# A change to a kernel

A Trainium2 kernel in raw Bass. Each change is traced through the code before it is run; then its result is given, and at the end why.

## The inputs

From the reference program:

~~~python
D_MODEL = 1024
BATCH = 1
SEQ = 512
DEPTH = 1
DEC_BATCH = 8
DEC_SEQ = 4
PAST_LEN = 4096
PAGE_SIZE = 128
MIX_WIDTH = D_MODEL
HGRN_WIDTH = MIX_WIDTH // 2
HGRN_HEADS = 4
HGRN_HEAD_DIM = HGRN_WIDTH // HGRN_HEADS
HGRN_KEY_DIM = 128
HGRN_KEY_WIDTH = HGRN_HEADS * HGRN_KEY_DIM
CONV_DIM = MIX_WIDTH - HGRN_WIDTH
CONV_GROUPS = 8
CONV_K = 3
IN_SIZES = [HGRN_KEY_WIDTH, HGRN_KEY_WIDTH, HGRN_WIDTH, HGRN_WIDTH,
            CONV_DIM, CONV_DIM, CONV_DIM]
N_IN = sum(IN_SIZES)
N_EXPERTS = 16
N_EXPERT_GROUPS = 4
EXPERTS_PER_GROUP = N_EXPERTS // N_EXPERT_GROUPS
TOP_K = 2
EXPERT_FF = 512
CHUNK = 64
ALPHA = (2 * DEPTH) ** 0.25
BETA = (8 * DEPTH) ** -0.25
LN_EPS = 1e-5
RMS_EPS = 1e-6
kernel_name = "hgrn2_shortconv_parallel_moe_decoder_step"
_drawn_inputs = setup_inputs
def setup_inputs(seed: int = 0) -> dict:
    key = jax.random.key(seed)
    ks = jax.random.split(key, 20)
    nrm = jax.random.normal
    f32 = jnp.float32
    return {
        "x_prompt": nrm(ks[0], (BATCH, SEQ, D_MODEL), f32),
        "x_sample": nrm(ks[1], (DEC_BATCH, DEC_SEQ, D_MODEL), f32),
        "state_hgrn": 0.5 * nrm(ks[2], (DEPTH, DEC_BATCH, HGRN_HEADS, HGRN_KEY_DIM, HGRN_HEAD_DIM), f32),
        "state_conv": nrm(ks[3], (DEPTH, DEC_BATCH, CONV_K - 1, CONV_DIM), f32),
        "w_in": nrm(ks[4], (DEPTH, D_MODEL, N_IN), f32) * D_MODEL ** -0.5,
        "w_out": nrm(ks[5], (DEPTH, MIX_WIDTH, D_MODEL), f32) * (MIX_WIDTH ** -0.5 * BETA),
        "lower_bounds": nrm(ks[6], (DEPTH, HGRN_KEY_WIDTH), f32),
        "hgrn_norm_g": 1.0 + 0.02 * nrm(ks[7], (DEPTH, HGRN_WIDTH), f32),
        "conv_w": nrm(ks[8], (DEPTH, CONV_K, CONV_DIM), f32) * CONV_K ** -0.5,
        "conv_norm_g": 1.0 + 0.02 * nrm(ks[9], (DEPTH, CONV_DIM), f32),
        "ln1_g": 1.0 + 0.02 * nrm(ks[10], (DEPTH, D_MODEL), f32),
        "ln1_b": 0.02 * nrm(ks[11], (DEPTH, D_MODEL), f32),
        "ln2_g": 1.0 + 0.02 * nrm(ks[12], (DEPTH, D_MODEL), f32),
        "ln2_b": 0.02 * nrm(ks[13], (DEPTH, D_MODEL), f32),
        "w_router": nrm(ks[14], (D_MODEL, N_EXPERTS), f32) * D_MODEL ** -0.5,
        "router_bias": 0.01 * nrm(ks[15], (N_EXPERTS,), f32),
        "w_gate": nrm(ks[16], (DEPTH, N_EXPERTS, D_MODEL, EXPERT_FF), f32) * D_MODEL ** -0.5,
        "w_up": nrm(ks[17], (DEPTH, N_EXPERTS, D_MODEL, EXPERT_FF), f32) * D_MODEL ** -0.5,
        "w_down": nrm(ks[18], (DEPTH, N_EXPERTS, EXPERT_FF, D_MODEL), f32) * (EXPERT_FF ** -0.5 * BETA),
    }
def setup_inputs(seed=0):
    import zlib
    import numpy as np
    out = dict(_drawn_inputs(seed))
    spreads = {}
    factors = {'ln2_g': 8.329, 'ln2_b': 7.927, 'router_bias': 3.388, 'hgrn_norm_g': 4.1}
    for name, (base, spread) in spreads.items():
        noise = np.random.default_rng([zlib.crc32(name.encode()), seed]).standard_normal(out[name].shape)
        drawn = base * np.exp(spread * noise) if base else spread * noise
        out[name] = __import__('jax').numpy.asarray(drawn.astype(out[name].dtype))
    for name, factor in factors.items():
        out[name] = (out[name] * factor).astype(out[name].dtype)
    return out
~~~

## The kernel

This version passes the check below. Parts that the changes do not touch are left out, as marked.

~~~python
from contextlib import ExitStack
import numpy as np
import concourse.bass as bass
from concourse import mybir
F32 = mybir.dt.float32
F32R = mybir.dt.float32r
U8 = mybir.dt.uint8
I32 = mybir.dt.int32
U32 = mybir.dt.uint32
ALU = mybir.AluOpType
ACT = mybir.ActivationFunctionType
AX = mybir.AxisListType.X
P = 128
D = 1024
KT = D // P
SEQ, DB, DS = 512, 8, 4
NS = DB * DS
T = SEQ + NS
HT = T // 2
NTT = (T + P - 1) // P
H = 4
NC = SEQ // P
LEVELS = 7
SLEVELS = 2
CW = 256
N_IN = 3584
NCH = N_IN // CW
NWO = D // CW
# ... lines 29 to 36 left out
ORDER = [("f", 2), ("f", 3), ("q", 0), ("q", 1), ("v", 4), ("v", 5), ("gc", 10), ("gc", 11),
         ("cx", 12), ("cx", 13), ("gb", 8), ("gb", 9), ("g", 6), ("g", 7)]
TOKEN_MAJOR = ("v", "g")
def out_tiles():
    out = []
    for o, (kind, _) in enumerate(ORDER):
        out += [(kind, o, j) for j in range(NTT if kind in TOKEN_MAJOR else CW // P)]
# ... lines 44 to 48 left out
C_ID, C_TRI, C_ONE, C_SEL, C_RST, C_SM = 0, 128, 256, 384, 416, 416 + T
C_QM = C_SM + 90
C_IO = C_QM + DB * NS
C_N = C_IO + P
SM_E16, SM_G4, SM_VAL, SM_SEQ, SM_TOK, SM_BLK = 0, 16, 20, 25, 33, 38
def constants():
    p = np.arange(P)
    c = np.zeros((P, C_N), np.float32)
    c[:, C_ID:C_ID + P] = np.eye(P)
    c[:, C_TRI:C_TRI + P] = p[:, None] < p[None, :]
# ... lines 59 to 61 left out
    t = np.arange(T)
    c[:, C_RST:C_RST + T] = np.where(t < SEQ, t % P != 0, (t - SEQ) % DS != 0)
# ... lines 64 to 69 left out
    s[:, SM_VAL:SM_VAL + NTT] = (np.arange(NTT)[None, :] * P + p[:, None]) < T
# ... lines 71 to 78 left out
def build(nc, a):
    ctx = ExitStack()
    def sem(name):
        return ctx.enter_context(nc.semaphore(name))
    with ctx:
        x1_dram = nc.dram_tensor("x1_by_token", (T, D), F32, kind="Internal").ap()
# ... lines 85 to 87 left out
        RA = ctx.enter_context(nc.sbuf_tensor("RA", [P, 68 * 256], F32R))
# ... lines 89 to 92 left out
        bank = [ctx.enter_context(nc.psum_tensor(f"bank{i}", [P, 512], F32)) for i in range(8)]
        def fa(off, n):
            return FA[:, off:off + n]
        const = fa(0, C_N)
        ident, tri = const[:, C_ID:C_ID + P], const[:, C_TRI:C_TRI + P]
        ones = const[:, C_ONE:C_ONE + P]
        groups = const[:, C_SEL:C_SEL + 32].rearrange("p (j g) -> p j g", j=4)
        reset = const[:, C_RST:C_RST + T]
        groups_t = const[0:8, C_RST:C_RST + 4 * P].rearrange("p (j c) -> p j c", j=4)
        small = const[:, C_SM:C_SM + 90]
        o_small = C_N
        params = fa(o_small, 88)
# ... lines 105 to 108 left out
        K = 256
        raw = [fa(8 * K + 2048 * i, 2048) for i in range(6)]
        raw += [fa(68 * K, 2048), fa(68 * K + 2 * H * T, 2048)]
        s0 = fa(32 * K, 4096).rearrange("p (b h v) -> p b h v", b=DB, h=H)
        A0 = 48 * K
        xn = fa(A0, NTT * D).rearrange("p (t n) -> p t n", t=NTT)
# ... lines 115 to 117 left out
        heads = lambda off: fa(off, H * T).rearrange("p (h t) -> p h t", h=H)
        q, k, b = heads(Q0), heads(Q0 + H * T), heads(Q0 + 2 * H * T)
        Z0 = Q0 + 3 * H * T
        z = heads(Z0)
        yc = heads(Z0)
        E0 = Z0 + H * T
        ex = [heads(E0), heads(E0 + H * T)]
        AT0 = E0 + 2 * H * T
# ... lines 126 to 129 left out
        sq = heads(U0)
# ... lines 131 to 134 left out
        k_tok = fa(E0 + H * T, H * NC * P).rearrange("p (h c k) -> p h c k", h=H, c=NC)
        state = fa(E0, NC * H * P).rearrange("p (c h v) -> p c h v", c=NC, h=H)
        k_tok_s = fa(Q0 + H * T, 512).rearrange("p (h k) -> p h k", h=H)
        v_msk = fa(Q0 + H * T + 512, DB * P).rearrange("p (b v) -> p b v", b=DB)
        h_gain = fa(Q0 + H * T + 1536, 512)
        B0 = Q0 + 2 * H * T
# ... lines 141 to 143 left out
        r_conv = fa(B0 + 1024, T)[0:8, :]
        xr = fa(E0, NTT * D).rearrange("p (t n) -> p t n", t=NTT)
        ln = fa(Q0, 4 * D).rearrange("p (i n) -> p i n", i=4)
        x1T = [fa(U0, 2 * D).rearrange("p (k t) -> p k t", k=KT),
               fa(B0, 2 * D).rearrange("p (k t) -> p k t", k=KT),
               fa(Z0 + 1024, KT * NS).rearrange("p (k t) -> p k t", k=KT)]
# ... lines 150 to 152 left out
        lg = fa(Z0 + 1024 + KT * NS, T)[0:E, :]
        xg = [fa(56 * K, D), fa(60 * K, D)]
        wr = fa(Z0, KT * E).rearrange("p (k e) -> p k e", k=KT)
        silu_g, hbuf = fa(64 * K, 512), fa(66 * K, 512)
        ysb = [fa(U0, D), fa(U0 + D, D)]
        y_a, y_b = fa(8 * K, NTT * D).rearrange("p (t n) -> p t n", t=NTT), \
            fa(28 * K, NTT * D).rearrange("p (t n) -> p t n", t=NTT)
        split = [[RA[:, (8 * (2 * s + w)) * K:(8 * (2 * s + w) + 8) * K] for w in range(2)] for s in range(3)]
        xT = [RA[:, 32 * K + w * KT * T:32 * K + (w + 1) * KT * T].rearrange("p (k t) -> p k t", k=KT)
              for w in range(2)]
# ... lines 163 to 170 stand in the diff
        s_xt, s_xh, s_xl = sem("x_transposed"), sem("xT_hi"), sem("xT_lo")
        s_pt, s_pp = sem("param_transposed"), sem("param_ready")
        s_zero, s_fill = sem("zero_tile"), sem("slots_filled")
        s_abs, s_lnf, s_b = sem("abs_z"), sem("ln1p"), sem("b_ready")
        s_d, s_e, s_z, s_p, s_pc = sem("exponent"), sem("decay"), sem("decayed_qk"), sem("pairs"), sem("pairs_used")
        s_ps = sem("sample_pairs_used")
# ... lines 177 to 214 left out
        act_tiles = [n for n, (kind, _, _) in enumerate(TILES) if kind not in BY_DVE]
        dve_tiles = [n for n, (kind, _, _) in enumerate(TILES) if kind in BY_DVE]
# ... lines 217 to 221 left out
        def tile_banks(n):
            return (bank[n % 4], None) if TILES[n][0] in TOKEN_MAJOR else (bank[n % 2], bank[2 + n % 2])
# ... lines 224 to 226 left out
        def tiles_of(o):
            return [n for n, t in enumerate(TILES) if t[1] == o]
        def halves(view, L, n):
            w = view[:, :, 0:n].rearrange("p h (n s l) -> p h n s l", s=2, l=L)
            return w[:, :, :, 0, :], w[:, :, :, 1, :], w[:, :, :, 0, L - 1:L]
        def conv_pieces(h, pb, ps):
# ... lines 233 to 238 stand in the diff
            return slice(tt * P, min((tt + 1) * P, T))
        NP_LEVELS = (LEVELS + 1) * H
        OV_ORDER = (0, 1, 4, 5, 2, 3)
        mv1 = rt[:, 8:8 + 2 * NTT].rearrange("p (t s) -> p t s", s=2)
        eps_rms, eps_ln = rt[:, 20:21], rt[:, 21:22]
        shift = rt[:, 128:128 + NTT]
# ... lines 245 to 250 left out
        R0 = Z0 + KT * E
# ... lines 252 to 294 left out
            return 6 * bi + j - 1
        def split_slot(bi, j):
            if isinstance(bi, int) and bi == 0:
                return {0: 0, 1: 1, 4: 2, 5: 1}[j]
            if isinstance(bi, int) and bi == E:
                return j - 2
# ... lines 301 to 324 stand in the diff
                if c == NCH:
                    sp.wait_ge(s_fill, 16)
                    sp.dma_start(s0, a["state_hgrn"][0].rearrange("b h k v -> k b h v")).then_inc(s_s0, 16)
            sp.wait_ge(s_cbo, 1)
            sp.dma_start(a["out_conv_prompt"][0, 0, :, :], cb_out[0:2, :]).then_inc(s_cbs, 16)
            sp.dma_start(a["out_conv_sample"][0].rearrange("b j n -> (b j) n"), cb_out[2:18, :]).then_inc(s_cbs, 16)
# ... lines 331 to 337 left out
            sp.dma_start(xr[:, 0:4, :], a["x_prompt"][0].rearrange("(t p) n -> p t n", p=P)).then_inc(s_xr, 16)
            sp.dma_start(xr[0:NS, 4, :], a["x_sample"].rearrange("b t n -> (b t) n")).then_inc(s_xr, 16)
            for i, name in enumerate(("ln1_g", "ln1_b")):
# ... lines 341 to 355 left out
            def load(n, src):
                slot, _ = raw_place(n)
                sp.dma_start(raw[slot], src).then_inc(m_raw[slot], 16)
# ... lines 359 to 368 left out
            sp.wait_ge(s_lo, NCH + NWO - 2)
            load(0, source(0, 0, None))
            sp.wait_ge(s_lo, NCH + NWO - 1)
            load(1, source(1, 0, None))
            sp.wait_ge(s_lo, NCH + NWO)
# ... lines 374 to 395 left out
            with sp.If(0 < n_over):
                with sp.Fori(0, NOV // RING) as i:
                    for r in range(RING):
                        v = RING * i + r
                        with sp.If(v < n_over):
                            e = sp.value_load(itab[0:1, bass.ds(v + 1, 1)], min_val=0, max_val=E - 1)
                            for o, j in enumerate(OV_ORDER):
# ... lines 403 to 418 left out
        def _(pool):
            nc.gpsimd.memset(fa(32 * K, D), 0.0).then_inc(s_zero, 1)
            pool.wait_ge(s_zero, 1)
            pool.wait_ge(s_xl, 2 * NTT)
            fill_src = fa(32 * K, D).unsqueeze(1).broadcast_to([P, NOV, D])
            pool.wait_ge(s_lo, 2)
            pool.dma_start(yg_dram[E * P:NBLK * P, :].rearrange("(b p) n -> p b n", p=P), fill_src).then_inc(s_fill, 16)
            def exponents(l):
                L, n = 1 << l, T if l < SLEVELS else SEQ
# ... lines 428 to 432 left out
                nc.gpsimd.tensor_tensor(dr, br, mb, ALU.subtract)
                nc.gpsimd.tensor_tensor(dl, mb, bl, ALU.subtract).then_inc(s_d, 1)
# ... lines 435 to 438 left out
            for (c0, c1, w) in ((0, SEQ, P), (SEQ, T, DS)):
                bv = b[:, :, c0:c1].rearrange("p h (c t) -> p h c t", t=w)
                dv = ex[0][:, :, c0:c1].rearrange("p h (c t) -> p h c t", t=w)
                last = nc.gpsimd.tensor_tensor(dv, bv[:, :, :, w - 1:w].broadcast_to(list(bv.shape)), bv, ALU.subtract)
# ... lines 443 to 445 left out
            seq_cols = const[:, C_QM:C_QM + DB * NS].rearrange("p (b t) -> p b t", b=DB)
            for h in range(H):
                last = nc.gpsimd.tensor_tensor(q_msk[:, h], q[:, h, SEQ:T].unsqueeze(1).broadcast_to([P, DB, NS]), seq_cols, ALU.mult)
            last.then_inc(s_qm, 1)
            pool.wait_ge(s_hg, 16)
            for o in (NCH - 2, NCH - 1):
                half = slice((o % 2) * CW, (o % 2) * CW + CW)
                pool.wait_ge(s_eva, act_tiles.index(tiles_of(o)[-1]) + 1)
                nc.gpsimd.tensor_tensor(sg[:, 0:4, half], sg[:, 0:4, half],
                                        h_gain[:, half].unsqueeze(1).broadcast_to([P, 4, CW]), ALU.mult)
# ... lines 456 to 473 left out
            for n, j in enumerate((0, 1, 4)):
                pool.wait_ge(m_hi, n + 1)
                sl = split[split_slot(0, j)]
                nc.gpsimd.tensor_tensor(sl[1], raw[n], sl[0].bitcast(F32), ALU.subtract).then_inc(m_lo, 1)
# ... lines 478 to 517 left out
            for tt in range(NTT):
                rows = NS if tt == NTT - 1 else P
                for n, dst in enumerate((y_a, y_b)):
# ... lines 521 to 526 left out
            for par in range(2):
                pool.wait_ge(m_st[par], 16 * (E // 2))
        @block.scalar
        def _(act):
            chain = [0]
            def link(ins):
# ... lines 533 to 553 stand in the diff
                    if kind in BY_DVE:
                        continue
                    act.wait_ge(s_tile, n + 1)
                    pb, ps = tile_banks(n)
                    if kind in TOKEN_MAJOR:
                        rows = P if j < 4 else NS
                        dst, func = (v_tok, ACT.Copy) if kind == "v" else (sg, ACT.Silu)
                        nc.scalar.activation(dst[0:rows, j, (o % 2) * CW:(o % 2) * CW + CW], pb[0:rows, 0:CW],
# ... lines 562 to 564 left out
                    cols = [(pb[:, 0:HT], slice(0, HT)), (ps[:, 0:HT], slice(HT, T))]
                    if kind == "f":
                        for src, c in cols:
                            nc.scalar.activation(z[:, h, c], src, ACT.Copy)
                        for src, c in cols:
                            last = nc.scalar.activation(k[:, h, c], src, ACT.Sigmoid, scale=-1.0)
                        last.then_inc(s_eva, 1)
                    elif kind == "gc":
                        for dst, src in conv_pieces(h, pb, ps):
                            last = nc.scalar.activation(dst, src, ACT.Copy)
                        last.then_inc(s_eva, 1)
                    else:
                        for src, c in cols:
                            last = nc.scalar.activation(q[:, h, c], src, ACT.Silu)
                        last.then_inc(s_eva, 1)
            for o in range(NCH + 1):
# ... lines 581 to 588 left out
                if 0 <= l < LEVELS:
                    act.wait_ge(s_d, l + 1)
                    n = T if l < SLEVELS else SEQ
                    nc.scalar.activation(ex[l % 2][:, :, 0:n], ex[l % 2][:, :, 0:n], ACT.Exp).then_inc(s_e, 1)
                if o == 9:
                    act.wait_ge(s_selt, 1)
                    act.wait_ge(s_b, H)
                    nc.scalar.activation(const[0:8, C_RST:C_RST + 4 * P], bank[7][0:8, :], ACT.Copy).then_inc(s_sel, 1)
                if o == NCH - 1:
# ... lines 598 to 602 left out
                    nc.scalar.activation(sq[:, :, :], yc[:, :, :], ACT.Square).then_inc(s_csq, 1)
                    act.wait_ge(s_cbt, 1)
                    nc.scalar.activation(cb_out[0:18, :], bank[7][0:18, :], ACT.Copy).then_inc(s_cbo, 1)
                if o == NCH:
                    for g in range(2):
                        act.wait_ge(s_cms, g + 1)
                        nc.scalar.activation(r_conv[:, g * HT:(g + 1) * HT], bank[6 + g][0:8, 0:HT], ACT.Sqrt,
                                             bias=eps_rms[0:8, :], scale=1.0 / 64).then_inc(s_crt, 1)
            evacuate(NCH - 1)
            for j in range(4):
                act.wait_ge(s_cf, 2 * j + 2)
                nc.scalar.activation(xT[0][:, 4 + j, :], yc[:, j, :], ACT.Copy).then_inc(s_ch, 1)
            hi(NCH + 1)
# ... lines 616 to 622 left out
            def o_hi(i):
# ... lines 624 to 626 left out
                nc.scalar.activation(xT[0][:, 0:4, tok(tt)], o_bank(tt)[:, 0:4 * rows].rearrange("p (h t) -> p h t", h=H),
                                     ACT.Copy).then_inc(s_oh_, 1)
# ... lines 629 to 639 left out
            hi(NCH + 2)
            hi(NCH + 3)
# ... lines 642 to 647 left out
            def copy_x1T(tt):
                n = P if tt < 4 else NS
                for hf in range(2):
                    m = 2 * tt + hf
                    act.wait_ge(s_1t, m + 1)
                    nc.scalar.activation(x1T[tt // 2][:, 4 * hf:4 * hf + 4, (tt % 2) * P:(tt % 2) * P + n],
                                         bank[1 + m % 4][:, 0:4 * n].rearrange("p (k t) -> p k t", k=4), ACT.Copy).then_inc(s_1c, 1)
# ... lines 655 to 660 left out
            for g in range(3):
                act.wait_ge(s_lgt, g + 1)
                n = 2 * P if g < 2 else NS
                last = nc.scalar.activation(lg[:, 2 * g * P:2 * g * P + n], bank[5 + g][0:E, 0:n], ACT.Copy)
# ... lines 665 to 667 left out
            for n, j in enumerate((0, 1, 4)):
                act.wait_ge(m_raw[n], 16)
                nc.scalar.activation(split[split_slot(0, j)][0], raw[n], ACT.Copy).then_inc(m_hi, 1)
            def mhi(bi, j, s=None, i=0):
# ... lines 672 to 676 left out
                nc.scalar.activation(split[split_slot(bi, j)][0], raw[place], ACT.Copy).then_inc(m_hi, 1)
            def x_hi(bi, par):
                for c in range(2):
                    act.wait_ge(m_t, bi + 1)
                    nc.scalar.activation(xgT[par][0][:, 4 * c:4 * c + 4, :], bank[c][:, :].rearrange("p (k t) -> p k t", k=4),
                                         ACT.Copy).then_inc(m_th, 1)
            def h_hi(bi):
                act.wait_ge(m_ht, bi + 1)
                nc.scalar.activation(hT[0][:, :, :], bank[4][:, :].rearrange("p (k t) -> p k t", k=4),
                                     ACT.Copy).then_inc(m_hh, 1)
# ... lines 687 to 691 left out
            def y_half(bi, par):
# ... lines 693 to 695 left out
                nc.scalar.activation(ysb[par][:, 0:512], bank[5][:, :], ACT.Copy).then_inc(m_ya, 1)
            def step(bi, par, s=None, i=0):
                first, last = isinstance(bi, int) and bi == 0, isinstance(bi, int) and bi == E - 1
                after = None if s is None else s + 1
                if not first:
# ... lines 701 to 703 left out
                if first:
# ... lines 705 to 709 left out
                if not last and not first:
# ... lines 711 to 713 left out
                if not first:
# ... lines 715 to 731 left out
            with act.If(0 < n_over):
                with act.Fori(0, NOV // RING) as i:
                    for r in range(RING):
                        v, par = RING * i + r, r % 2
                        with act.If(v < n_over):
                            x_hi(E + v, par)
                            for s in range(6):
# ... lines 739 to 743 left out
                                nc.scalar.activation(split[s % 3][0], raw[place], ACT.Copy).then_inc(m_hi, 1)
# ... lines 745 to 750 left out
                            nc.scalar.activation(ysb[par][:, 0:512], bank[5][:, :], ACT.Copy).then_inc(m_ya, 1)
# ... lines 752 to 758 left out
        def _(dve):
            tt_, ts_, stt = nc.vector.tensor_tensor, nc.vector.tensor_scalar, nc.vector.scalar_tensor_tensor
            chain = [0]
            def link(ins):
                chain[0] += 1
                ins.then_inc(s_dv, 1)
                dve.wait_ge(s_dv, chain[0])
# ... lines 766 to 782 stand in the diff
                    kind, _, j = TILES[n]
                    if kind not in BY_DVE:
                        continue
                    dve.wait_ge(s_tile, n + 1)
                    pb, ps = tile_banks(n)
                    h = 2 * (o % 2) + j
                    if kind == "cx":
                        if o == 8 and j == 0:
                            dve.wait_ge(s_eva, act_tiles.index(tiles_of(7)[1]) + 1)
                            dve.wait_ge(s_pp, 1)
                        us = u[:, h, 2 + SEQ:UW].rearrange("p (b t) -> p b t", b=DB)
                        link(nc.vector.memset(u[:, h, 0:2], 0.0))
                        for dst, src in conv_pieces(h, pb, ps):
                            last = tt_(dst, dst, src, ALU.mult)
                        last.then_inc(s_evd, 1)
                        link(nc.vector.tensor_copy(us[:, :, 0:2],
                                                   params[:, 20:84].rearrange("p (b j t) -> p b j t", b=DB, j=2)[:, :, :, h]))
                        dve.wait_ge(s_evd, dve_tiles.index(n) + 1)
                        yp, ys = yc[:, h, 0:SEQ], yc[:, h, SEQ:T].rearrange("p (b t) -> p b t", b=DB)
# ... lines 802 to 809 left out
                    else:
                        tt_(yc[:, h, 0:HT], yc[:, h, 0:HT], pb[:, 0:HT], ALU.mult)
                        tt_(yc[:, h, HT:T], yc[:, h, HT:T], ps[:, 0:HT], ALU.mult).then_inc(s_evd, 1)
            def decayed(l):
                L, n = 1 << l, T if l < SLEVELS else SEQ
# ... lines 815 to 820 left out
            def take_pairs(li):
                for h in range(H):
                    p = li * H + h
                    dve.wait_ge(s_p, p + 1)
                    src = bank[4 + p % 3][:, :].rearrange("p (c t) -> p c t", c=NC)
                    if li == 0:
                        tt_(att[:, h, :, :], src, ident.unsqueeze(1).broadcast_to([P, NC, P]), ALU.mult).then_inc(s_pc, 1)
                    else:
                        m = masks[:, (li - 1) * P:li * P].unsqueeze(1).broadcast_to([P, NC, P])
                        nc.vector.copy_predicated(att[:, h, :, :], m, src).then_inc(s_pc, 1)
                if li <= SLEVELS:
                    src = bank[7][0:NS, 0:H * NS].rearrange("p (h t) -> p h t", h=H)
                    if li == 0:
                        tt_(att_s[0:NS], src, ident[0:NS, 0:NS].unsqueeze(1).broadcast_to([NS, H, NS]), ALU.mult).then_inc(s_ps, 1)
                    else:
                        m = masks[0:NS, (li - 1) * P:(li - 1) * P + NS].unsqueeze(1).broadcast_to([NS, H, NS])
                        nc.vector.copy_predicated(att_s[0:NS], m, src).then_inc(s_ps, 1)
                    dve.wait_ge(s_ps, li + 1)
                dve.wait_ge(s_pc, H * (li + 1))
            for o_ in range(NCH + 1):
                if o_ >= 2:
                    evacuate(o_ - 2)
                l = o_ - FIRST_LEVEL_STEP
# ... lines 844 to 850 stand in the diff
                    dve.wait_ge(s_eva, 4)
                    stt(ex[0][:, :, :], z[:, :, :], -1.0, z[:, :, :], ALU.mult, ALU.max).then_inc(s_abs, 1)
                if o_ == 4:
                    dve.wait_ge(s_lnf, 1)
                    link(stt(z[:, :, :], z[:, :, :], 0.0, ex[0][:, :, :], ALU.min, ALU.subtract))
                    for h in range(H):
# ... lines 857 to 862 left out
                if o_ == NCH - 1:
# ... lines 864 to 866 left out
                    link(nc.vector.tensor_copy(s0_decay.rearrange("p (b h) -> p h b", h=H), ex[1][:, :, SEQ + DS - 1:T:DS]))
# ... lines 868 to 876 left out
            for m in range(8):
                j, cols = m // 2, slice((m % 2) * HT, (m % 2 + 1) * HT)
                dve.wait_ge(s_cbc, m + 1)
                stt(yc[:, j, cols], yc[:, j, cols], params[:, 16 + j:17 + j], bank[6 + m % 2][:, 0:HT], ALU.mult,
                    ALU.mult).then_inc(s_cf, 1)
            for c in range(NC):
                dve.wait_ge(s_su, c + 1)
                pb = bank[4 + c % 2]
                if c == 0:
                    nc.vector.tensor_copy(state[:, 0, :, :], pb[:, :].rearrange("p (h v) -> p h v", h=H)).then_inc(s_st, 1)
                else:
                    dve.wait_ge(s_st, c)
                    for h in range(H):
                        last = stt(state[:, c, h, :], state[:, c - 1, h, :], p_decay[:, h, c:c + 1], pb[:, h * P:(h + 1) * P],
# ... lines 891 to 893 left out
                tt_(xT[1][:, 4 + c, :], yc[:, c, :], f(xT[0][:, 4 + c, :]), ALU.subtract).then_inc(s_cl, 1)
            def o_lo(i):
# ... lines 896 to 898 left out
                tt_(xT[1][:, 0:4, tok(tt)], o_bank(tt)[:, 0:4 * rows].rearrange("p (h t) -> p h t", h=H),
                    f(xT[0][:, 0:4, tok(tt)]), ALU.subtract).then_inc(s_ol, 1)
            dve.wait_ge(s_sg, 2)
            for i, tt in enumerate(range(NTT)):
# ... lines 903 to 919 left out
            lo(NCH + 1)
# ... lines 921 to 931 left out
            for c in range(NWO):
                for tt in range(NTT):
# ... lines 934 to 936 left out
                    dst = xr[0:rows, tt, c * CW:(c + 1) * CW]
                    stt(dst, dst, ALPHA, w_bank(n)[0:rows, 0:CW], ALU.mult, ALU.add).then_inc(s_wc, 1)
# ... lines 939 to 943 left out
                    if c == NWO - 1:
# ... lines 945 to 952 left out
                if c < 2:
                    lo(NCH + 2 + c)
                if c == 0:
                    dve.wait_ge(s_s0d, 1)
                if c < NWO - 1:
# ... lines 958 to 981 left out
            tt_(t3(r_l), t3(r_l), bc(mx, E), ALU.subtract).then_inc(s_rl, 1)
# ... lines 983 to 1005 left out
            link(ts_(t4(pm), gmask, 1.0, None, ALU.subtract))
# ... lines 1007 to 1030 left out
            link(tt_(on_, ob, nb, ALU.subtract))
            link(ts_(on_, on_, float(P), float(E * P - P), ALU.mult, ALU.add))
            link(tt_(on_, on_, small[:, SM_BLK:SM_BLK + E], ALU.subtract))
# ... lines 1034 to 1037 left out
            for n, oh in enumerate((r_o1, r_o2)):
# ... lines 1039 to 1043 left out
            tt_(in_blk, from_blk[:, :, 0:NBLK], from_blk[:, :, 1:NBLK + 1], ALU.subtract).then_inc(s_dv, 1)
# ... lines 1045 to 1048 left out
            for n in range(2):
                tt_(in_blk[:, n * NTT:(n + 1) * NTT], in_blk[:, n * NTT:(n + 1) * NTT], tok_ids, ALU.mult)
                sl = slice(n * NTT, (n + 1) * NTT)
                tt_(row_hot[:, sl], const[:, C_IO:C_IO + P].unsqueeze(1).broadcast_to([P, NTT, P]),
# ... lines 1053 to 1063 left out
            def mlo(bi, j, s=None, i=0):
                place, _ = raw_place(count_of(bi if s is None else s, j) - 1, i)
                dve.wait_ge(m_hi, count_of(bi, j))
                sl = split[split_slot(bi, j)]
                tt_(sl[1], raw[place], f(sl[0]), ALU.subtract).then_inc(m_lo, 1)
            def x_lo(bi, par):
                for c in range(2):
                    dve.wait_ge(m_th, 2 * bi + c + 1)
                    tt_(xgT[par][1][:, 4 * c:4 * c + 4, :], bank[c][:, :].rearrange("p (k t) -> p k t", k=4),
                        f(xgT[par][0][:, 4 * c:4 * c + 4, :]), ALU.subtract).then_inc(m_tl, 1)
            def h_lo(bi):
                dve.wait_ge(m_hh, bi + 1)
                tt_(hT[1][:, :, :], bank[4][:, :].rearrange("p (k t) -> p k t", k=4), f(hT[0][:, :, :]),
                    ALU.subtract).then_inc(m_hl, 1)
# ... lines 1078 to 1088 left out
            def step(bi, par, s=None, i=0):
                first, last = isinstance(bi, int) and bi == 0, isinstance(bi, int) and bi == E - 1
                after = None if s is None else s + 1
                if not first:
# ... lines 1093 to 1095 left out
                if first:
# ... lines 1097 to 1100 left out
                if not last and not first:
# ... lines 1102 to 1104 left out
                if not first:
# ... lines 1106 to 1124 left out
            with dve.If(0 < n_over):
                with dve.Fori(0, NOV // RING) as i:
                    for r in range(RING):
                        v, par = RING * i + r, r % 2
                        with dve.If(v < n_over):
                            x_lo(E + v, par)
                            for s in range(6):
# ... lines 1132 to 1134 left out
                                tt_(split[s % 3][1], raw[raw_place(6 * E + 6 * r + s)[0]], f(split[s % 3][0]), ALU.subtract).then_inc(m_lo, 1)
# ... lines 1136 to 1153 left out
            for tt in range(NTT):
                rows = P if tt < 4 else NS
                dve.wait_ge(s_ga[tt], 32)
                for n, y in enumerate((y_a, y_b)):
# ... lines 1158 to 1162 left out
                dve.wait_ge(s_dv, chain[0])
                nc.vector.bn_aggr(mv1[:, tt, :], stats[:, tt, :]).then_inc(s_fvar, 1)
                if tt:
                    final_gain(tt - 1)
                shift_scale(tt, s_fstd, s_fnm)
            final_gain(NTT - 1)
# ... lines 1169 to 1190 stand in the diff
                for n in tiles_of(o):
                    kind, _, j = TILES[n]
                    if n >= 2:
                        wait_evacuated(pe, bank_before(n))
                    pb, ps = tile_banks(n)
                    if kind in TOKEN_MAJOR:
                        rows = P if j < 4 else NS
                        for kt in range(KT):
                            for i, (x_, w_) in enumerate(((0, wh), (0, wl), (1, wh))):
                                last = mm(pb[0:rows, 0:CW], xT[x_][:, kt, tok(j)], w_[:, kt, :],
                                          start=(kt == 0 and i == 0), stop=(kt == KT - 1 and i == 2))
                    else:
                        for kt in range(KT):
                            for i, (w_, x_) in enumerate(((wh, 0), (wh, 1), (wl, 0))):
                                first, end = kt == 0 and i == 0, kt == KT - 1 and i == 2
                                lhs = w_[:, kt, j * P:(j + 1) * P]
                                mm(pb[:, 0:HT], lhs, xT[x_][:, kt, 0:HT], start=first, stop=end)
                                last = mm(ps[:, 0:HT], lhs, xT[x_][:, kt, HT:T], start=first, stop=end)
                    last.then_inc(s_tile, 1)
                    if o == NCH - 1 and j:
                        spread(2 * j - 2)
                        spread(2 * j - 1)
            def spread(m):
                if m == 0:
                    pe.wait_ge(s_crc, 1)
                if m >= 2:
                    pe.wait_ge(s_cf, m - 1)
                mm(bank[6 + m % 2][:, 0:HT], groups_t[:, m // 2, :], r_conv[:, (m % 2) * HT:(m % 2 + 1) * HT],
                   start=True, stop=True).then_inc(s_cbc, 1)
# ... lines 1220 to 1225 stand in the diff
                if li <= SLEVELS:
                    if li:
                        pe.wait_ge(s_ps, li)
                    for h in range(H):
                        last = mm(bank[7][0:NS, h * NS:(h + 1) * NS], lf[:, h, SEQ:T], rf[:, h, SEQ:T], start=True, stop=True)
                for h in range(H):
                    p = li * H + h
                    if p >= 3:
                        pe.wait_ge(s_pc, p - 2)
                    for c in range(NC):
                        cols = slice(c * P, (c + 1) * P)
# ... lines 1237 to 1243 stand in the diff
                if o_ == 7:
                    pe.wait_ge(s_ps, SLEVELS + 1)
                    for j in range(4):
                        last = tr(bank[7][0:8, j * P:(j + 1) * P], groups[:, j, :], ident)
                    last.then_inc(s_selt, 1)
                if o_ == 11:
                    pe.wait_ge(s_cb, 4)
                    pe.wait_ge(s_sel, 1)
                    for j in range(4):
                        last = tr(bank[7][0:18, j * P:(j + 1) * P], cb[:, j, :], ident)
                    last.then_inc(s_cbt, 1)
                if o_ == 12:
                    pe.wait_ge(s_kx, 1)
                    for m in range(H + 1):
                        if m >= 2:
                            pe.wait_ge(s_ktc, m - 1)
                        if m < H:
                            for c in range(NC):
                                last = tr(bank[4 + m % 2][:, c * P:(c + 1) * P], k[:, m, c * P:(c + 1) * P], ident)
                        else:
                            for h in range(H):
                                last = tr(bank[4][0:NS, h * P:(h + 1) * P], k[:, h, SEQ:T], ident)
# ... lines 1266 to 1269 left out
                    for g in range(2):
                        for j in range(4):
                            last = mm(bank[6 + g][0:8, 0:HT], groups[:, j, :], sq[:, j, g * HT:(g + 1) * HT],
# ... lines 1273 to 1277 left out
            def update(c):
                if c >= 2:
                    pe.wait_ge(s_st, c - 1)
                for h in range(H):
                    last = mm(bank[4 + c % 2][:, h * P:(h + 1) * P], k_tok[:, h, c, :], v_tok[:, c, h * P:(h + 1) * P],
                              start=True, stop=True)
                last.then_inc(s_su, 1)
            def prompt_o(c):
                cols = slice(c * P, (c + 1) * P)
                if c:
                    pe.wait_ge(s_st, c)
                for h in range(H):
                    vh = slice(h * P, (h + 1) * P)
                    last = mm(bank[c][:, vh], att[:, h, c, :], v_tok[:, c, vh], start=True, stop=(c == 0))
                    if c:
                        last = mm(bank[c][:, vh], q[:, h, cols], state[:, c - 1, h, :], start=False, stop=True)
# ... lines 1294 to 1305 left out
            def turn_o(i):
                rows = P if i < 4 else NS
                pe.wait_ge(s_on, i + 1)
                for h in range(H):
                    last = tr(o_bank(i)[:, h * rows:(h + 1) * rows], o_n[i % 2][0:rows, h * P:(h + 1) * P],
                              ident[0:rows, 0:rows])
                last.then_inc(s_ot, 1)
            for h in range(H):
                vh = slice(h * P, (h + 1) * P)
                mm(bank[6][0:NS, vh], att_s[0:NS, h, :], v_tok[0:NS, 4, vh], start=True, stop=False)
                for bi in range(DB):
                    last = mm(bank[6][0:NS, vh], q_msk[:, h, bi, :], s0[:, bi, h, :], start=False, stop=(bi == DB - 1))
# ... lines 1318 to 1322 left out
            for c in range(NWO):
                pe.wait_ge(s_lo, NCH + c + 1)
                wh, wl = chunk_weights((NCH + c) % 2, 0), chunk_weights((NCH + c) % 2, 1)
                for tt in range(NTT):
# ... lines 1327 to 1332 left out
                    for kt in range(KT):
                        for i, (x_, w_) in enumerate(((0, wh), (0, wl), (1, wh))):
                            last = mm(w_bank(n)[0:rows, 0:CW], xT[x_][:, kt, tok(tt)], w_[:, kt, :],
                                      start=(kt == 0 and i == 0), stop=(kt == KT - 1 and i == 2))
# ... lines 1337 to 1339 left out
                if c < NWO - 1:
                    for h, g in ((c, 0), (c, 1)) if c < 2 else ((2, 0), (2, 1), (3, 0), (3, 1)):
# ... lines 1342 to 1344 left out
                        mm(bank[1 + g][:, :], k_tok_s[0:NS, h, :], v_msk[0:NS, 4 * g:4 * g + 4, :],
                           start=True, stop=True).then_inc(s_sus, 1)
            def logits(g):
                t0, t1 = 2 * g * P, min((2 * g + 2) * P, T)
                pe.wait_ge(s_1c, min(4 * g + 4, 2 * NTT))
                pb = bank[5 + g][0:E, 0:t1 - t0]
                for kt in range(KT):
                    last = mm(pb, wr[:, kt, :], x1T[g][:, kt, :], start=(kt == 0), stop=(kt == KT - 1))
# ... lines 1353 to 1355 left out
            for tt in range(NTT):
# ... lines 1357 to 1361 left out
                for hf in range(2):
                    m = 2 * tt + hf
                    if m == 2:
                        pe.wait_ge(s_wc, NWO * NTT)
                    if m >= 4:
                        pe.wait_ge(s_1c, m - 3)
                    for j in range(4):
                        kt = 4 * hf + j
                        last = tr(bank[1 + m % 4][:, j * rows:(j + 1) * rows], xr[0:rows, tt, kt * P:(kt + 1) * P],
                                  ident[0:rows, 0:rows])
# ... lines 1372 to 1376 left out
            for tt in range(NTT):
                rows = P if tt < 4 else NS
                last = tr(bank[3][0:rows, tt * E:(tt + 1) * E], lg[:, tok(tt)], ident[0:E, 0:E])
            last.then_inc(s_lg, 1)
            pe.wait_ge(s_oh, 1)
            mm(bank[4][:, 0:NE], tri, choice, start=True, stop=True)
            mm(bank[4][:, NE:2 * NE], ones, choice, start=True, stop=True).then_inc(s_rk, 1)
            for n in range(2):
                pe.wait_ge(s_hot, n + 1)
                for tt in range(NTT):
                    rows, i = P if tt < 4 else NS, n * NTT + tt
                    last = mm(bank[5][:, 0:NBLK], row_hot[0:rows, i, :], in_blk[0:rows, i, :], start=(i == 0),
                              stop=(i == 2 * NTT - 1))
            last.then_inc(s_tab, 1)
            def x_turn(bi, par):
# ... lines 1392 to 1394 left out
                for c in range(2):
                    for t in range(4):
                        last = tr(bank[c][:, t * P:(t + 1) * P], xg[par][:, c * 512 + t:(c + 1) * 512:4], ident)
                last.then_inc(m_t, 1)
            def gate_up(out, par, slot, c, wait):
                pe.wait_ge(m_lo, wait)
                w = [split[slot][i].rearrange("p (t n) -> p t n", t=4) for i in range(2)]
                for t in range(4):
                    kt = 4 * c + t
                    for i, (x_, w_) in enumerate(((0, 0), (0, 1), (1, 0))):
                        last = mm(out[:, :], xgT[par][x_][:, kt, :], w[w_][:, t, :],
                                  start=(kt == 0 and i == 0), stop=(kt == KT - 1 and i == 2))
                last.then_inc(m_use, 1)
            def down(slot, c, wait):
                pe.wait_ge(m_lo, wait)
                w = [split[slot][i].rearrange("p (t n) -> p t n", t=2) for i in range(2)]
                for t in range(2):
                    kt = 2 * c + t
                    for i, (x_, w_) in enumerate(((0, 0), (0, 1), (1, 0))):
                        for g in range(2):
                            last = mm(bank[5 + g][:, :], hT[x_][:, kt, :], w[w_][:, t, 512 * g:512 * g + 512],
                                      start=(kt == 0 and i == 0), stop=(kt == 3 and i == 2))
                last.then_inc(m_use, 1)
            def h_turn(bi):
# ... lines 1419 to 1421 left out
                for kt in range(4):
                    c, t = kt // 2, kt % 2
                    last = tr(bank[4][:, kt * P:(kt + 1) * P], hbuf[:, c * 256 + t:(c + 1) * 256:2], ident)
# ... lines 1425 to 1430 left out
            def step(bi, par):
                first, last = isinstance(bi, int) and bi == 0, isinstance(bi, int) and bi == E - 1
                pe.wait_ge(m_tl, 2 * bi + 2)
                if not first:
                    pe.wait_ge(m_sg, bi)
                gate_up(bank[2], par, 0, 0, count_of(bi, 0))
                if not first:
                    h_turn(bi - 1)
                gate_up(bank[2], par, 1, 1, count_of(bi, 1))
                if not first:
# ... lines 1441 to 1478 left out
_INS = ["x_prompt", "x_sample", "state_hgrn", "state_conv", "w_in", "w_out", "hgrn_norm_g", "conv_w", "conv_norm_g",
# ... lines 1480 to 1482 left out
def kernel(**inputs):
# ... lines 1484 to 1486 left out
    const_f32, const_mask = constants()
    arrays = {name: np.ascontiguousarray(inputs[name]) for name in _INS}
    arrays["const_f32"], arrays["const_mask"] = const_f32, const_mask
# ... lines 1490 to 1496 left out
~~~

## The check

Each version is built for the chip and then run in the instruction-level simulator with its race detector on. The run must end, and the outputs must be finite and agree with the reference within bounds. A version can fail by a data race, a semaphore race, a deadlock, NaN or inf, wrong values, a read of memory that it has not written, or a refusal by the build. The simulator fills memory that was never written with NaN and refuses most reads of bytes that still belong to an earlier tile. The race detector takes semaphore waits and drains, with what follows from them, as order. Queue order serves between TensorE's matmuls and transposes, except in the row-tile case below; on another engine it does not order a compute instruction's write after an earlier compute instruction's read, whatever the distance. It also counts as data races, when nothing orders them, two engines on one PSUM bank and 32-partition quadrant, reads included; two matmuls from different row tiles of one tiling mode into one bank and quadrant; and two Pool instructions in which different Q7 cores both read or both write the same 16 partitions, the cores being counted from each operand's start partition. A wait on an engine's compute instruction covers its earlier compute instructions. Most reads of SBUF or PSUM bytes last written under another tensor's name are refused, padding included.

## Change 1, to the kernel above

~~~diff
--- before.py
+++ after.py
@@ -163,8 +163,9 @@
         xgT = [[RA[:, (48 + 8 * par + 4 * w) * K:(52 + 8 * par + 4 * w) * K].rearrange("p (k t) -> p k t", k=KT)
                 for w in range(2)] for par in range(2)]
         hT = [RA[:, (64 + 2 * w) * K:(66 + 2 * w) * K].rearrange("p (k t) -> p k t", k=4) for w in range(2)]
+        s_id, s_w0, s_h0, s_l0 = sem("ident_in"), sem("w0_first_half_in"), sem("hi_first_half"), sem("lo_first_half")
         s_const, s_mask, s_par, s_s0 = sem("const_in"), sem("mask_in"), sem("param_in"), sem("s0_in")
-        s_x = [sem(f"x_in{i}") for i in range(NTT)]
+        s_x = [sem(f"x_in{i}") for i in range(2 * NTT)]
         s_raw = [sem(f"raw_in{i}") for i in range(3)]
         s_hi, s_lo, s_tile = sem("hi_done"), sem("lo_done"), sem("tile_made")
         s_eva, s_evd = sem("evacuated_by_act"), sem("evacuated_by_dve")
@@ -233,6 +234,8 @@
             us = u[:, h, 2 + SEQ:UW].rearrange("p (b t) -> p b t", b=DB)
             return [(u[:, h, 2:2 + HT], pb[:, 0:HT]), (u[:, h, 2 + HT:2 + SEQ], ps[:, 0:SEQ - HT]),
                     (us[:, :, 2:2 + DS], ps[:, SEQ - HT:HT].rearrange("p (b t) -> p b t", b=DB))]
+        def x_bank(m):
+            return m if m < 8 else m - 4
         def chunk_weights(s, w):
             return split[s][w].rearrange("p (k n) -> p k n", k=KT)
         def tok(tt):
@@ -301,24 +304,30 @@
             return j % 3
         @block.sync
         def _(sp):
-            sp.dma_start(const, a["const_f32"]).then_inc(s_const, 16)
+            sp.dma_start(const[:, C_ID:C_ID + P], a["const_f32"][:, C_ID:C_ID + P]).then_inc(s_id, 16)
             w_in = a["w_in"][0].rearrange("(k p) n -> p k n", p=P)
             w_out = a["w_out"][0].rearrange("(k p) n -> p k n", p=P)
             def load_w(c):
                 src = w_in[:, :, ORDER[c][1] * CW:(ORDER[c][1] + 1) * CW] if c < NCH \
                     else w_out[:, :, (c - NCH) * CW:(c - NCH + 1) * CW]
                 sp.dma_start(raw[c % 3].rearrange("p (k n) -> p k n", k=KT), src).then_inc(s_raw[c % 3], 16)
-            for tt in range(4):
-                sp.dma_start(xn[:, tt, :], a["x_prompt"][0, tt * P:(tt + 1) * P, :]).then_inc(s_x[tt], 16)
-            sp.dma_start(xn[0:NS, 4, :], a["x_sample"].rearrange("b t n -> (b t) n")).then_inc(s_x[4], 16)
-            load_w(0)
+            w0 = w_in[:, :, ORDER[0][1] * CW:(ORDER[0][1] + 1) * CW]
+            for hf in range(2):
+                cols, ks = slice(512 * hf, 512 * hf + 512), slice(4 * hf, 4 * hf + 4)
+                for tt in range(4):
+                    sp.dma_start(xn[:, tt, cols], a["x_prompt"][0, tt * P:(tt + 1) * P, cols]).then_inc(s_x[NTT * hf + tt], 16)
+                sp.dma_start(xn[0:NS, 4, cols], a["x_sample"].rearrange("b t n -> (b t) n")[:, cols]).then_inc(s_x[NTT * hf + 4], 16)
+                sp.dma_start(raw[0].rearrange("p (k n) -> p k n", k=KT)[:, ks, :], w0[:, ks, :]).then_inc(
+                    s_w0 if hf == 0 else s_raw[0], 16)
+            load_w(1)
             pr = sq[:, 0, 0:P]
+            sp.dma_start(const[:, C_TRI:C_N], a["const_f32"][:, C_TRI:C_N]).then_inc(s_const, 16)
             sp.dma_start(fa(E0, LEVELS * P), a["const_mask"]).then_inc(s_mask, 16)
             sp.dma_start(pr[0:4, :], a["hgrn_norm_g"].rearrange("a (t p) -> (a t) p", p=P)).then_inc(s_par, 16)
             sp.dma_start(pr[4:16, :], a["conv_w"].rearrange("a j (t p) -> (a j t) p", p=P)).then_inc(s_par, 16)
             sp.dma_start(pr[16:20, :], a["conv_norm_g"].rearrange("a (t p) -> (a t) p", p=P)).then_inc(s_par, 16)
             sp.dma_start(pr[20:84, :], a["state_conv"].rearrange("a b j (t p) -> (a b j t) p", p=P)).then_inc(s_par, 16)
-            for c in range(1, NCH + NWO):
+            for c in range(2, NCH + NWO):
                 if c >= 3:
                     sp.wait_ge(s_lo, c - 2)
                 load_w(c)
@@ -533,21 +542,28 @@
                 chain[0] += 1
                 ins.then_inc(s_ac, 1)
                 act.wait_ge(s_ac, chain[0])
-            for m in range(2 * NTT):
-                tt, hf = m // 2, m % 2
-                n = P if tt < 4 else NS
-                act.wait_ge(s_xt, m + 1)
-                src = bank[m % 7][:, 0:4 * n].rearrange("p (k t) -> p k t", k=4)
-                nc.scalar.activation(xT[0][:, 4 * hf:4 * hf + 4, tok(tt)], src, ACT.Copy).then_inc(s_xh, 1)
-            act.wait_ge(s_pt, 1)
-            nc.scalar.activation(params[:, 0:84], bank[7][:, 0:84], ACT.Copy).then_inc(s_pp, 1)
+            def x_hi_front(hf):
+                for tt in range(NTT):
+                    m = NTT * hf + tt
+                    n = P if tt < 4 else NS
+                    act.wait_ge(s_xt, m + 1)
+                    src = bank[x_bank(m)][:, 0:4 * n].rearrange("p (k t) -> p k t", k=4)
+                    nc.scalar.activation(xT[0][:, 4 * hf:4 * hf + 4, tok(tt)], src, ACT.Copy).then_inc(s_xh, 1)
+            x_hi_front(0)
+            act.wait_ge(s_w0, 16)
+            nc.scalar.activation(split[0][0][:, 0:1024], raw[0][:, 0:1024], ACT.Copy).then_inc(s_h0, 1)
+            x_hi_front(1)
             def hi(o):
                 act.wait_ge(s_raw[o % 3], 16 * (o // 3 + 1))
                 if 2 <= o < NCH + 2:
                     act.wait_ge(s_tile, tiles_of(o - 2)[-1] + 1)
                 elif o >= NCH + 2:
                     act.wait_ge(s_w, NTT * (o - 1 - NCH))
-                nc.scalar.activation(split[o % 2][0], raw[o % 3], ACT.Copy).then_inc(s_hi, 1)
+                cs = slice(1024 if o == 0 else 0, 2048)
+                nc.scalar.activation(split[o % 2][0][:, cs], raw[o % 3][:, cs], ACT.Copy).then_inc(s_hi, 1)
+                if o == 1:
+                    act.wait_ge(s_pt, 1)
+                    nc.scalar.activation(params[:, 0:84], bank[7][:, 0:84], ACT.Copy).then_inc(s_pp, 1)
             def evacuate(o):
                 for n in tiles_of(o):
                     kind, _, j = TILES[n]
@@ -766,17 +782,22 @@
             f = lambda r: r.bitcast(F32)
             nc.vector.memset(eps_rms, RMS_EPS)
             link(nc.vector.memset(eps_ln, LN_EPS))
-            for m in range(2 * NTT):
-                tt, hf = m // 2, m % 2
-                n = P if tt < 4 else NS
-                dve.wait_ge(s_xh, m + 1)
-                src = bank[m % 7][:, 0:4 * n].rearrange("p (k t) -> p k t", k=4)
-                tt_(xT[1][:, 4 * hf:4 * hf + 4, tok(tt)], src, f(xT[0][:, 4 * hf:4 * hf + 4, tok(tt)]),
-                    ALU.subtract).then_inc(s_xl, 1)
-            dve.wait_ge(s_const, 16)
+            def x_lo_front(hf):
+                for tt in range(NTT):
+                    m = NTT * hf + tt
+                    n = P if tt < 4 else NS
+                    dve.wait_ge(s_xh, m + 1)
+                    src = bank[x_bank(m)][:, 0:4 * n].rearrange("p (k t) -> p k t", k=4)
+                    tt_(xT[1][:, 4 * hf:4 * hf + 4, tok(tt)], src, f(xT[0][:, 4 * hf:4 * hf + 4, tok(tt)]),
+                        ALU.subtract).then_inc(s_xl, 1)
+            x_lo_front(0)
+            dve.wait_ge(s_h0, 1)
+            tt_(split[0][1][:, 0:1024], raw[0][:, 0:1024], f(split[0][0][:, 0:1024]), ALU.subtract).then_inc(s_l0, 1)
+            x_lo_front(1)
             def lo(o):
                 dve.wait_ge(s_hi, o + 1)
-                tt_(split[o % 2][1], raw[o % 3], f(split[o % 2][0]), ALU.subtract).then_inc(s_lo, 1)
+                cs = slice(1024 if o == 0 else 0, 2048)
+                tt_(split[o % 2][1][:, cs], raw[o % 3][:, cs], f(split[o % 2][0][:, cs]), ALU.subtract).then_inc(s_lo, 1)
             par_g = lambda base, j: params[:, base + j:base + j + 1]
             def evacuate(o):
                 for n in tiles_of(o):
@@ -844,7 +865,8 @@
                 if 0 <= l - 1 <= LEVELS:
                     take_pairs(l - 1)
                 lo(o_)
-                if o_ == 0:
+                if o_ == 1:
+                    dve.wait_ge(s_const, 16)
                     dve.wait_ge(s_mask, 16)
                     link(nc.vector.tensor_copy(masks[:, :], fa(E0, LEVELS * P)))
                 if o_ == 3:
@@ -1169,22 +1191,41 @@
         @block.tensor
         def _(pe):
             mm, tr = nc.tensor.matmul, nc.tensor.transpose
-            pe.wait_ge(s_const, 16)
-            for m in range(2 * NTT):
-                tt, hf = m // 2, m % 2
-                rows = P if tt < 4 else NS
-                pe.wait_ge(s_x[tt], 16)
-                if m >= 7:
-                    pe.wait_ge(s_xl, m - 6)
-                for j in range(4):
-                    kt = 4 * hf + j
-                    last = tr(bank[m % 7][:, j * rows:(j + 1) * rows], xn[0:rows, tt, kt * P:(kt + 1) * P],
-                              ident[0:rows, 0:rows])
-                last.then_inc(s_xt, 1)
-            pe.wait_ge(s_par, 64)
-            tr(bank[7][:, 0:84], sq[0:84, 0, 0:P], ident[0:84, 0:84]).then_inc(s_pt, 1)
-            pe.wait_ge(s_xl, 2 * NTT)
-            pe.wait_ge(s_pp, 1)
+            def turn_x(hf):
+                for tt in range(NTT):
+                    m = NTT * hf + tt
+                    rows = P if tt < 4 else NS
+                    pe.wait_ge(s_x[m], 16)
+                    if m >= 8:
+                        pe.wait_ge(s_xl, m - 3)
+                    for j in range(4):
+                        kt = 4 * hf + j
+                        last = tr(bank[x_bank(m)][:, j * rows:(j + 1) * rows], xn[0:rows, tt, kt * P:(kt + 1) * P],
+                                  ident[0:rows, 0:rows])
+                    last.then_inc(s_xt, 1)
+            pe.wait_ge(s_id, 16)
+            turn_x(0)
+            def project_first():
+                wh, wl = chunk_weights(0, 0), chunk_weights(0, 1)
+                pe.wait_ge(s_xl, NTT)
+                pe.wait_ge(s_l0, 1)
+                for hf in range(2):
+                    if hf:
+                        turn_x(1)
+                        pe.wait_ge(s_xl, 2 * NTT)
+                        pe.wait_ge(s_lo, 1)
+                    for n in range(2):
+                        pb, ps = tile_banks(n)
+                        for kt in range(4 * hf, 4 * hf + 4):
+                            for i, (w_, x_) in enumerate(((wh, 0), (wh, 1), (wl, 0))):
+                                first, end = kt == 0 and i == 0, kt == KT - 1 and i == 2
+                                lhs = w_[:, kt, n * P:(n + 1) * P]
+                                mm(pb[:, 0:HT], lhs, xT[x_][:, kt, 0:HT], start=first, stop=end)
+                                last = mm(ps[:, 0:HT], lhs, xT[x_][:, kt, HT:T], start=first, stop=end)
+                        if hf:
+                            last.then_inc(s_tile, 1)
+                pe.wait_ge(s_par, 64)
+                tr(bank[7][:, 0:84], sq[0:84, 0, 0:P], ident[0:84, 0:84]).then_inc(s_pt, 1)
             def project(o):
                 pe.wait_ge(s_lo, o + 1)
                 wh, wl = chunk_weights(o % 2, 0), chunk_weights(o % 2, 1)
@@ -1220,6 +1261,7 @@
             def pairs(li):
                 if li == 0:
                     pe.wait_ge(s_eva, 8)
+                    pe.wait_ge(s_pp, 1)
                 else:
                     pe.wait_ge(s_z, li)
                 lf, rf = (k, q) if li == 0 else (ex[(li - 1) % 2], ex[(li - 1) % 2])
@@ -1237,7 +1279,10 @@
                         last = mm(bank[4 + p % 3][:, cols], lf[:, h, cols], rf[:, h, cols], start=True, stop=True)
                     last.then_inc(s_p, 1)
             for o_ in range(NCH):
-                project(o_)
+                if o_ == 0:
+                    project_first()
+                else:
+                    project(o_)
                 li = o_ - FIRST_LEVEL_STEP + 1
                 if 0 <= li <= LEVELS:
                     pairs(li)
~~~

### Trace

1. Hunks, in order.
 - Semaphores: adds `s_id`, `s_w0`, `s_h0`, `s_l0`, and `s_x` grows from 5 to 10.
 - `x_bank(m)`: m 0..7 map to banks 0..7, 8 to bank 4, 9 to bank 5.
 - SP: the constant load is split at column 128. The x loads and w chunk 0 are split in halves, chunk 1 comes early, and the loop starts at 2.
 - ACT: the x copies go by half, with the first half of w0 between them. `hi(0)` covers columns 1024..2047, and the params copy moves into `hi(1)`.
 - DVE: the same split. The `s_const` wait and the masks copy move to `o_ == 1`.
 - PE: `turn_x`, and `project_first` with accumulation split around `turn_x(1)`. The params transpose comes after it.
 - `pairs(0)` gains a wait on `s_pp`; step 0 calls `project_first`.

2. SP loads. hf=0 writes `xn[:, tt, 0:512]` under s_x[0..4] and raw[0] k 0..3 under `s_w0`. hf=1 writes columns 512..1023 under s_x[5..9] and k 4..7 under `s_raw[0]`. Each semaphore gets a single 16 in this phase. PE reads half hf through kt = 4*hf+j, columns kt*128, so m = 5*hf+tt matches `pe.wait_ge(s_x[m], 16)`; the last is m=9, s_x[9]. The Trainium skill says that DMAs on one queue are not ordered in completion. No wait here relies on such an order, because every piece has its own full count.

3. Does the count on `s_raw[0]` still fit `16 * (o // 3 + 1)`? Chunk 0 gives 16 from its second half and chunk 3 gives 32. Chunk 3 is issued after `s_lo >= 1`, which is after hi(0) and lo(0). Could it overwrite the first half of raw[0] too early? DVE's first-half subtract precedes lo(0) on DVE and is covered by the wait on lo(0). ACT's first-half read is covered by `dve.wait_ge(s_h0, 1)`. Chunk 1 goes to raw[1] at 16K..24K, apart from xn at 48K..68K. Chunks 1 and 2 need no wait.

4. Banks of `turn_x`. m=0..4 go to banks 0..4, m=5,6,7 to 5,6,7, m=8 to 4, m=9 to 5. At m=8 PE waits s_xl >= 5, which is DVE's read of m=4 in bank 4; that read followed ACT's through `s_xh`. At m=9 it waits s_xl >= 6, the read of m=5 in bank 5. Banks 5..7 are first used in hf=1. ACT and DVE take the same `x_bank(m)`, DVE after `s_xh >= m+1`, so the two never meet in a bank on one m. With different m in flight the banks differ: ACT at m=8 (bank 4) needs PE's transpose, which needed DVE's m=4 done. ACT at m=9 likewise needs DVE's m=5 done.

5. Does `project_first` hit a bank still being read? Tiles 0 and 1 use (0,2) and (1,3). `pe.wait_ge(s_xl, NTT)` is 5, so m=0..3 are read by both engines. In hf=0, kt=0..3 reads xT of all 544 tokens for k 0..3; the five s_xl increments cover exactly those. Weights k 0..3 are columns 0..1023, with `s_l0` after `s_h0`. In hf=1 PE waits for s_xl 10 and s_lo 1, covering k 4..7.

6. Does the split accumulation survive? `start` is true only at kt=0, i=0, `stop` only at kt=7, i=2. The Trainium skill says that a `first_mm` clears bits over its own 2 KiB bank and written quadrants only. The groups open during `turn_x(1)` are in banks 0..3, and the transposes write 5,6,7,4,5. Within hf=0 the four accumulations each have their own bank. The partial sums stay intact. All matmuls are full 128 rows, and the 32-row transposes of m=4 and m=9, which go to banks 4 and 5, also read operands that start at partition 0, so no two row tiles meet in a bank.

7. Tile signals. `last.then_inc(s_tile, 1)` runs only in hf=1, for n=0 then n=1, giving 2. `last` is the ps matmul, and pb's precedes it; matmuls complete in order. `hi(2)` waits s_tile 2 before overwriting split[0], also correct for the half-0 readers.

8. Deadlock? ACT: s_xt 1..5, s_w0, h0, then s_xt 6..10, then hi(0), hi(1), then `s_pt`. PE: s_xl 5, s_l0, hf=0, turn_x(1) with s_xl 5 and 6, then s_xl 10, s_lo 1, hf=1, s_par, and the params transpose. DVE: s_xh 1..5, s_h0, l0, s_xh 6..10, lo(0) on s_hi 1. Everything PE needs before `s_pt` comes from hi(0) or earlier, and ACT raises s_hi to 2 before waiting on s_pt. The params DMAs have no wait before them. No cycle.

9. Bank 7 and params. m=7 is read by both engines before s_xl 10, and the params transpose follows that wait. Next use of bank 7 is in `pairs(0)`, guarded by `pe.wait_ge(s_pp, 1)`. Projection tiles stay in banks 0..3. The first printed DVE read of params, in "cx", has its own `dve.wait_ge(s_pp, 1)`, and later DVE reads follow it. PE's read of `sq[0:84, 0]` now happens later. ACT's conv evacuations are behind its `s_pt` wait. Other writers of the region whose placement is left out cannot be settled, but evacuation of tile 2 or later needs PE past the params transpose.

10. Constants. PE reads ident after `s_id`. DVE's reads of ident in `take_pairs` follow s_xh, s_xt and thus `s_id`. Who reads columns from 128 on before `s_const`? DVE waits at `o_ == 1`, ahead of its printed uses. PE's `groups` at `o_ == 7` follows `s_ps >= 3`, a DVE increment after that wait. ACT's overwrite of `C_RST` waits s_selt and s_b, both downstream of it. Pool's `seq_cols` comes after exponents built on DVE's b; its exact wait is left out.

11. Masks. The DMA into E0 is read by DVE at step 1 after `s_mask`, and the link completes before DVE writes `ex[0]` at `o_ == 3`. Evacuation into z and k lies at other offsets. SP issues the masks DMA before any wait.

12. Legality. Slices of 1024 fp32 keep both operands in place with equal shapes; `split` is written by ACT Copy and a DVE subtract as before, in F32R. DVE's x subtract has one PSUM input. Nine more semaphores are added; the full total rests on lines left out, and the Trainium skill gives 256 as the limit.

13. Weighing. No fault was found. The riskiest new access is the m=8 transpose into bank 4 while groups are open in banks 0..3; `pe.wait_ge(s_xl, m - 3)` and the separate banks close it. Next is bank 7 between the params copy and `pairs(0)`, closed by the new `s_pp` wait. The residue is in omitted readers of params or constants that once leaned on PE's early waits. The forecast is a pass.

Verdict before the run: it passes the check (chance of passing: 88 in 100).

### Result

The version passed the check. It also gave the right result on a Trainium2 chip.

## Why change 1 passed

A near version failed with a semaphore race:

~~~text
SemaphoreRace: PE (I-3139) waits for semaphore $108 x_in0 >= 16, which can be met by SP (I-53) (incremented it to 16) and also by SP (I-59) (incremented it to 32): on hardware the wait may pass after either.
~~~

From that version to this one:

~~~diff
--- before.py
+++ after.py
@@ -166,5 +166,5 @@
         s_id, s_w0, s_h0, s_l0 = sem("ident_in"), sem("w0_first_half_in"), sem("hi_first_half"), sem("lo_first_half")
         s_const, s_mask, s_par, s_s0 = sem("const_in"), sem("mask_in"), sem("param_in"), sem("s0_in")
-        s_x = [sem(f"x_in{i}") for i in range(NTT)]
+        s_x = [sem(f"x_in{i}") for i in range(2 * NTT)]
         s_raw = [sem(f"raw_in{i}") for i in range(3)]
         s_hi, s_lo, s_tile = sem("hi_done"), sem("lo_done"), sem("tile_made")
@@ -316,6 +316,6 @@
                 cols, ks = slice(512 * hf, 512 * hf + 512), slice(4 * hf, 4 * hf + 4)
                 for tt in range(4):
-                    sp.dma_start(xn[:, tt, cols], a["x_prompt"][0, tt * P:(tt + 1) * P, cols]).then_inc(s_x[tt], 16)
-                sp.dma_start(xn[0:NS, 4, cols], a["x_sample"].rearrange("b t n -> (b t) n")[:, cols]).then_inc(s_x[4], 16)
+                    sp.dma_start(xn[:, tt, cols], a["x_prompt"][0, tt * P:(tt + 1) * P, cols]).then_inc(s_x[NTT * hf + tt], 16)
+                sp.dma_start(xn[0:NS, 4, cols], a["x_sample"].rearrange("b t n -> (b t) n")[:, cols]).then_inc(s_x[NTT * hf + 4], 16)
                 sp.dma_start(raw[0].rearrange("p (k n) -> p k n", k=KT)[:, ks, :], w0[:, ks, :]).then_inc(
                     s_w0 if hf == 0 else s_raw[0], 16)
@@ -1196,5 +1196,5 @@
                     m = NTT * hf + tt
                     rows = P if tt < 4 else NS
-                    pe.wait_ge(s_x[tt], 16 * hf + 16)
+                    pe.wait_ge(s_x[m], 16)
                     if m >= 8:
                         pe.wait_ge(s_xl, m - 3)
~~~

The easiest place to break was the split x load. Each token tile of `xn` now arrives as two DMAs from SP with no wait between them. In the near version both halves incremented `s_x[tt]`, and PE waited `16 * hf + 16`. For `x_in0` the message names SP I-53 (to 16) and SP I-59 (to 32), either of which could meet PE's wait for 16. I-53 and I-59 are likely the two halves of tile 0: five x DMAs and one w0 DMA per half put them six apart.

The Trainium skill's DMA page says why this matters. The engines of a DMA finish independently, each adding its own +1. Increments of a later DMA in flight can fill an earlier one's count before its data has landed, so in-flight buffers that are waited for one by one each need their own semaphore.

The passing version has `sem(f"x_in{i}") for i in range(2 * NTT)`, increments `s_x[NTT * hf + tt]` and waits `pe.wait_ge(s_x[m], 16)` with m = 5*hf + tt. Each of the ten gets a single 16. The w0 halves are likewise kept apart by `s_w0` and `s_raw[0]`.

The accumulations left open in banks 0 to 3 also hold, because `turn_x(1)` writes only banks 5, 6, 7, 4 and 5, and bank 4 is reused only after `s_xl` 5.

The trace in hindsight. The forecast was right. Step 2 decided it, matching m = 5*hf + tt to one full count per DMA; step 3 did the same for `s_raw[0]`. Steps 4 to 6 close the bank reuse and the split accumulation.

Step 9 left open other writers of the `sq` region, step 10 Pool's wait before `seq_cols`, and step 12 the semaphore total; all three rest on left-out lines. The pass settles them: the build accepted the kernel, no race was reported, and the separate chip run gave the right result.

To carry over. When one DMA is split into pieces that can be in flight together and are waited for one by one, check that each piece has its own semaphore. A threshold below the full total on a shared one does not tell which piece has landed.
